# A change to a kernel

A Trainium2 kernel in Tile for eight cores. Each change is traced through the code before it is run; then its result is given, and at the end why.

## The reference

~~~python
import jax, jax.numpy as jnp
from jax import lax
import numpy as np
D_MODEL = 2048
BATCH = 1
SEQ = 1024
DEPTH = 1
N_MIXERS = 3
EXPAND = 2
D_INNER = EXPAND * D_MODEL
CHUNK = 128
A_GROUPS = 8
A_GROUP_DIM = D_INNER // A_GROUPS
B_GROUPS = 8
B_GROUP_DIM = D_INNER // B_GROUPS
POOL_WINDOWS = (2, 4, 8, 16)
C_GROUPS = len(POOL_WINDOWS)
C_GROUP_DIM = D_INNER // C_GROUPS
EPS = 1e-6
kernel_name = "hybrid_gmlp_fnet_pool_encoder"
def _layers_of_kind(kind):
    return len(range(kind, DEPTH, N_MIXERS))
def rmsnorm(x, g):
    xf = x.astype(jnp.float32)
    y = xf * lax.rsqrt(jnp.mean(xf * xf, axis=-1, keepdims=True) + EPS)
    return (y * g.astype(jnp.float32)).astype(x.dtype)
def gmlp_mixer(h, w_in, v_gain, w_s, b_s):
    bsz, seq, _ = h.shape
    z = h @ w_in
    u, v, gate = jnp.split(z, 3, axis=-1)
    u = jax.nn.gelu(u)
    v = rmsnorm(jax.nn.gelu(v), v_gain)
    vc = v.reshape(bsz, seq // CHUNK, CHUNK, A_GROUPS, A_GROUP_DIM)
    sv = jnp.einsum('gpq,bnqgc->bnpgc', w_s, vc) + b_s.T[None, None, :, :, None]
    y = u * sv.reshape(bsz, seq, D_INNER)
    return y, gate
def fourier_mixer(h, w_in, w_mix):
    bsz, seq, _ = h.shape
    z = h @ w_in
    xb, gate = jnp.split(z, 2, axis=-1)
    xg = xb.reshape(bsz, seq, B_GROUPS, B_GROUP_DIM).astype(jnp.float32)
    f = jnp.fft.fft2(xg, axes=(1, 3), norm="ortho").real.astype(xb.dtype)
    y = jnp.einsum('bsgc,gcd->bsgd', f, w_mix).reshape(bsz, seq, D_INNER)
    return y, gate
def pool_mixer(h, w_in, w_mix, scale):
    bsz, seq, _ = h.shape
    z = h @ w_in
    xc, gate = jnp.split(z, 2, axis=-1)
    xg = xc.reshape(bsz, seq, C_GROUPS, C_GROUP_DIM)
    t = jnp.arange(seq)
    pooled = []
    for gi, w in enumerate(POOL_WINDOWS):
        xi = xg[:, :, gi, :].astype(jnp.float32)
        csum = jnp.pad(lax.cumsum(xi, axis=1), ((0, 0), (1, 0), (0, 0)))
        lo = jnp.clip(t - w // 2, 0, seq - 1)
        hi = jnp.clip(t + w - 1 - w // 2, 0, seq - 1)
        wsum = jnp.take(csum, hi + 1, axis=1) - jnp.take(csum, lo, axis=1)
        cnt = (hi - lo + 1).astype(jnp.float32)[None, :, None]
        pooled.append(wsum / cnt - xi)
    p = jnp.stack(pooled, axis=2).astype(xc.dtype)
    y = jnp.einsum('bsgc,gcd->bsgd', p, w_mix).reshape(bsz, seq, D_INNER) * scale
    return y, gate
def setup_float32(seed: int = 0) -> dict:
    key = jax.random.key(0)
    ks = jax.random.split(key, 20)
    na, nb, nc = _layers_of_kind(0), _layers_of_kind(1), _layers_of_kind(2)
    f32 = jnp.float32
    nrm = lambda k, shape, s: jax.random.normal(k, shape, f32) * s
    din = D_MODEL ** -0.5
    dout = D_INNER ** -0.5
    return {
        "x": jax.random.normal(ks[0], (BATCH, SEQ, D_MODEL), f32),
        "a_norm": 1.0 + nrm(ks[1], (na, D_MODEL), 0.05),
        "a_w_in": nrm(ks[2], (na, D_MODEL, 3 * D_INNER), din),
        "a_v_gain": 1.0 + nrm(ks[3], (na, D_INNER), 0.05),
        "a_w_s": nrm(ks[4], (na, A_GROUPS, CHUNK, CHUNK), 0.5 * CHUNK ** -0.5),
        "a_b_s": 1.0 + nrm(ks[5], (na, A_GROUPS, CHUNK), 0.1),
        "a_w_out": nrm(ks[6], (na, D_INNER, D_MODEL), dout),
        "b_norm": 1.0 + nrm(ks[7], (nb, D_MODEL), 0.05),
        "b_w_in": nrm(ks[8], (nb, D_MODEL, 2 * D_INNER), din),
        "b_w_mix": nrm(ks[9], (nb, B_GROUPS, B_GROUP_DIM, B_GROUP_DIM), B_GROUP_DIM ** -0.5),
        "b_w_out": nrm(ks[10], (nb, D_INNER, D_MODEL), dout),
        "c_norm": 1.0 + nrm(ks[11], (nc, D_MODEL), 0.05),
        "c_w_in": nrm(ks[12], (nc, D_MODEL, 2 * D_INNER), din),
        "c_w_mix": nrm(ks[13], (nc, C_GROUPS, C_GROUP_DIM, C_GROUP_DIM), C_GROUP_DIM ** -0.5),
        "c_scale": 1.0 + nrm(ks[14], (nc, D_INNER), 0.1),
        "c_w_out": nrm(ks[15], (nc, D_INNER, D_MODEL), dout),
        "final_norm": 1.0 + nrm(ks[16], (D_MODEL,), 0.05),
    }
def reference_float32(x, a_norm, a_w_in, a_v_gain, a_w_s, a_b_s, a_w_out,
              b_norm, b_w_in, b_w_mix, b_w_out,
              c_norm, c_w_in, c_w_mix, c_scale, c_w_out, final_norm):
    for i in range(DEPTH):
        kind, j = i % N_MIXERS, i // N_MIXERS
        if kind == 0:
            h = rmsnorm(x, a_norm[j])
            y, gate = gmlp_mixer(h, a_w_in[j], a_v_gain[j], a_w_s[j], a_b_s[j])
            w_out = a_w_out[j]
        elif kind == 1:
            h = rmsnorm(x, b_norm[j])
            y, gate = fourier_mixer(h, b_w_in[j], b_w_mix[j])
            w_out = b_w_out[j]
        else:
            h = rmsnorm(x, c_norm[j])
            y, gate = pool_mixer(h, c_w_in[j], c_w_mix[j], c_scale[j])
            w_out = c_w_out[j]
        x = x + (y * jax.nn.silu(gate)) @ w_out
    return rmsnorm(x, final_norm)
_drawn_inputs = setup_float32
def setup_float32(seed=0):
    import zlib
    import numpy as np
    out = dict(_drawn_inputs(seed))
    spreads = {}
    factors = {'a_v_gain': 6.355}
    for name, (base, spread) in spreads.items():
        noise = np.random.default_rng([zlib.crc32(name.encode()), seed]).standard_normal(out[name].shape)
        drawn = base * np.exp(spread * noise) if base else spread * noise
        out[name] = __import__('jax').numpy.asarray(drawn.astype(out[name].dtype))
    for name, factor in factors.items():
        out[name] = (out[name] * factor).astype(out[name].dtype)
    return out
def setup_inputs():
    return {k: jnp.asarray(v).astype(jnp.bfloat16) for k, v in setup_float32(0).items()}
def reference(**inputs):
    out = reference_float32(**{k: v.astype(jnp.float32) for k, v in inputs.items()})
    return jax.tree.map(lambda v: v.astype(jnp.bfloat16), out)
~~~

## The kernel

This version passes the check below.

~~~python
import concourse.tile as tile
from concourse import bass, mybir
from concourse.masks import make_identity
BF = mybir.dt.bfloat16
F32 = mybir.dt.float32
ACT = mybir.ActivationFunctionType
ALU = mybir.AluOpType
GROUP = [list(range(8))]
EPS = 1e-6
D, S, CI, K = 2048, 1024, 4096, 16
G = 512
T = 256
def input_shard_spec():
    c8 = ("core_a", "core_b", "hbm")
    return {
        "a_w_out": (None, None, c8),
        "a_w_s": (None, c8, None, None),
        "a_b_s": (None, c8, None),
        "a_v_gain": (None, c8),
    }
def kernel(tc: tile.TileContext, ins: dict, outs: list) -> None:
    nc = tc.nc
    x, w_in, w_out = ins["x"], ins["a_w_in"], ins["a_w_out"]
    out = outs[0]
    pid = nc.sync.partition_id()
    xr = x[0]
    w3 = w_in[0].rearrange("(k p) c -> p k c", p=128)
    from contextlib import ExitStack
    with ExitStack() as st:
        const = st.enter_context(tc.tile_pool(name="const", bufs=1))
        wp = st.enter_context(tc.tile_pool(name="wp", bufs=1))
        xin = st.enter_context(tc.tile_pool(name="xin", bufs=3))
        work = st.enter_context(tc.tile_pool(name="work", bufs=3))
        gat = st.enter_context(tc.tile_pool(name="gat", bufs=2))
        small = st.enter_context(tc.tile_pool(name="small", bufs=4))
        pm = st.enter_context(tc.tile_pool(name="pm", bufs=4, space=bass.MemoryType.PSUM))
        pt = st.enter_context(tc.tile_pool(name="pt", bufs=2, space=bass.MemoryType.PSUM))
        ps = st.enter_context(tc.tile_pool(name="ps", bufs=2, space=bass.MemoryType.PSUM))
        ident = const.tile([128, 128], BF, name="ident")
        make_identity(nc, ident[:])
        identf = const.tile([128, 128], F32, name="identf")
        make_identity(nc, identf[:])
        mhalf = const.tile([128, 8], F32, name="mhalf")
        nc.vector.memset(mhalf[:], -0.5)
        def rsq(o, i, eps):
            nc.vector.tensor_scalar(o, i, eps, None, ALU.add)
            nc.gpsimd.tensor_tensor(o, o, mhalf[:, 0:o.shape[1]], ALU.pow)
        hT = const.tile([128, K, S], BF, name="hT")
        vg = const.tile([128, 8, G], BF, name="vg")
        ssq = const.tile([128, 8], F32, name="ssq")
        xts = []
        for n in range(2):
            xt = xin.tile([128, D], BF, name="xt")
            nc.sync.dma_start(out=xt[:], in_=xr[n * 128:(n + 1) * 128, :])
            xts.append(xt)
        gr = const.tile([16, 128], BF, name="gr")
        nc.scalar.dma_start(out=gr[:], in_=ins["a_norm"][0].rearrange("(k p) -> k p", p=128))
        vr = const.tile([4, 128], BF, name="vr")
        nc.scalar.dma_start(out=vr[:], in_=ins["a_v_gain"][0].rearrange("(k p) -> k p", p=128))
        wsr = const.tile([128, 128], BF, name="wsr")
        nc.scalar.dma_start(out=wsr[:], in_=ins["a_w_s"][0, 0])
        bb = const.tile([128, 128], BF, name="bb")
        nc.scalar.dma_start(out=bb[:], in_=ins["a_b_s"][0, 0:1, :].to_broadcast([128, 128]))
        wv = wp.tile([128, K, G], BF, name="wv")
        for k in range(0, K, 4):
            nc.sync.dma_start(out=wv[:, k:k + 4, :], in_=w3[:, k:k + 4, bass.ds(pid * G + CI, G)])
        for n in range(2, 8):
            xt = xin.tile([128, D], BF, name="xt")
            nc.sync.dma_start(out=xt[:], in_=xr[n * 128:(n + 1) * 128, :])
            xts.append(xt)
        wu = wp.tile([128, K, G], BF, name="wu")
        wg = wp.tile([128, K, G], BF, name="wg")
        for k in range(0, K, 8):
            nc.sync.dma_start(out=wu[:, k:k + 8, :], in_=w3[:, k:k + 8, bass.ds(pid * G, G)])
        for k in range(0, K, 8):
            nc.sync.dma_start(out=wg[:, k:k + 8, :], in_=w3[:, k:k + 8, bass.ds(pid * G + 2 * CI, G)])
        wo = wp.tile([128, 32, 256], BF, name="wo")
        nc.sync.dma_start(out=wo[:], in_=w_out[0].rearrange("(k p) c -> p k c", p=128))
        xc = wp.tile([128, 8, 256], BF, name="xc")
        nc.sync.dma_start(out=xc[:], in_=xr[:, bass.ds(pid * 256, 256)].rearrange("(n p) c -> p n c", p=128))
        fn = const.tile([128, D], BF, name="fn")
        nc.sync.dma_start(out=fn[:], in_=ins["final_norm"][:].unsqueeze(0).to_broadcast([128, D]))
        tg = pt.tile([128, 1024], BF, name="tp")
        nc.tensor.transpose(tg[:, 0:16], gr[:], ident[0:16, 0:16])
        nc.tensor.transpose(tg[:, 16:20], vr[:], ident[0:4, 0:4])
        nc.tensor.transpose(tg[:, 128:256], wsr[:], ident[:])
        gk = const.tile([128, 20], F32, name="gk")
        nc.vector.tensor_scalar(gk[:], tg[:, 0:20], 1.0, None, ALU.mult)
        vgh = const.tile([128, 4], F32, name="vgh")
        nc.vector.tensor_scalar(vgh[:], tg[:, 16:20], 0.5, None, ALU.mult)
        wsT = const.tile([128, 128], BF, name="wsT")
        nc.vector.tensor_copy(wsT[:], tg[:, 128:256])
        bh = const.tile([128, 128], F32, name="bh")
        nc.vector.tensor_scalar(bh[:], bb[:], 0.5, None, ALU.mult)
        def fold(w):
            for k in range(K):
                nc.vector.tensor_scalar(w[:, k, :], w[:, k, :], gk[:, k:k + 1], None, ALU.mult)
        fold(wv)
        for n in range(8):
            xt = xts[n]
            sq = work.tile([128, D], BF, name="sq", tag="sq", bufs=1)
            s1 = small.tile([128, 1], F32, name="s1")
            nc.scalar.activation(sq[:], xt[:], ACT.Square, scale=float(D) ** -0.5, accum_out=s1[:])
            r1 = small.tile([128, 1], F32, name="r1")
            rsq(r1[:], s1[:], EPS)
            xn = work.tile([128, D], BF, name="xn", tag="xn", bufs=1)
            nc.vector.tensor_scalar(xn[:], xt[:], r1[:], None, ALU.mult)
            for h in range(2):
                tp = pt.tile([128, 1024], BF, name="tp")
                for k in range(8):
                    nc.tensor.transpose(tp[:, k * 128:(k + 1) * 128], xn[:, (h * 8 + k) * 128:(h * 8 + k + 1) * 128], ident[:])
                src = tp[:].rearrange("p (k t) -> p k t", k=8)
                dst = hT[:, h * 8:h * 8 + 8, n * 128:(n + 1) * 128]
                if h == 0:
                    nc.scalar.copy(dst, src)
                else:
                    nc.vector.tensor_copy(dst, src)
            pv = pm.tile([128, G], F32, name="mm")
            for k in range(K):
                nc.tensor.matmul(pv[:], hT[:, k, n * 128:(n + 1) * 128], wv[:, k, :], start=(k == 0), stop=(k == K - 1))
            nc.scalar.activation(vg[:, n, :], pv[:], ACT.Gelu_apprx_tanh)
            sq2 = work.tile([128, G], BF, name="sq2", tag="sq2", bufs=1)
            nc.scalar.activation(sq2[:], vg[:, n, :], ACT.Square, scale=float(CI) ** -0.5, accum_out=ssq[:, n:n + 1])
            if n == 2:
                fold(wu)
            if n == 4:
                fold(wg)
        tq = pt.tile([128, 512], F32, name="tq", tag="tp")
        nc.tensor.transpose(tq[0:8, 0:128], ssq[:], identf[:])
        mine = const.tile([8, 128], F32, name="mine")
        nc.vector.tensor_copy(mine[:], tq[0:8, 0:128])
        every = const.tile([8, 8, 128], F32, name="every")
        with tc.collective(replica_groups=GROUP, shared_outs=[every[:]], sems=1) as cc:
            inc = cc.remote_dma_broadcast_einops(every[:], mine[:], remote_sem=cc.sems[0], repeat="R p f -> S p R f")
            cc.wait_inc(cc.sems[0], inc, acquire=[every[:]])
        rv = const.tile([128, 8], F32, name="rv")
        wsn = const.tile([128, 8, 128], BF, name="wsn")
        def finish_stats():
            tr = pt.tile([128, 512], F32, name="tr", tag="tp")
            for r in range(8):
                nc.tensor.matmul(tr[:, 0:8], every[:, r, :], identf[0:8, 0:8], start=(r == 0), stop=(r == 7))
            rsq(rv[:], tr[:, 0:8], EPS)
            for n in range(8):
                nc.vector.tensor_scalar(wsn[:, n, :], wsT[:], rv[:, n:n + 1], None, ALU.mult)
        first = True
        for b in range(S // T):
            t0 = b * T
            yT = work.tile([128, 4, T], BF, name="yT", tag="yT", bufs=2)
            ugs = []
            for j in range(4):
                pu = pm.tile([128, G], F32, name="mm")
                for k in range(K):
                    nc.tensor.matmul(pu[:, 0:T], wu[:, k, j * 128:(j + 1) * 128], hT[:, k, t0:t0 + T], start=(k == 0), stop=(k == K - 1))
                pg = pm.tile([128, G], F32, name="mm")
                for k in range(K):
                    nc.tensor.matmul(pg[:, 0:T], wg[:, k, j * 128:(j + 1) * 128], hT[:, k, t0:t0 + T], start=(k == 0), stop=(k == K - 1))
                us = work.tile([128, T], BF, name="us", tag="us")
                nc.scalar.activation(us[:], pu[:, 0:T], ACT.Gelu_apprx_tanh)
                th = work.tile([128, T], F32, name="th", tag="th")
                nc.scalar.activation(th[:], pg[:, 0:T], ACT.Tanh, scale=0.5)
                gt = work.tile([128, T], BF, name="gt", tag="gt")
                nc.vector.scalar_tensor_tensor(gt[:], th[:], 1.0, pg[:, 0:T], ALU.add, ALU.mult)
                ug = work.tile([128, T], BF, name="ug", tag="ug", bufs=8)
                nc.vector.tensor_tensor(ug[:], us[:], gt[:], ALU.mult)
                ugs.append(ug)
            if first:
                finish_stats()
                first = False
            for j in range(4):
                pS = ps.tile([128, G], F32, name="pS")
                for c in range(T // 128):
                    n = b * (T // 128) + c
                    nc.tensor.matmul(pS[:, c * 128:(c + 1) * 128], vg[:, n, j * 128:(j + 1) * 128], wsn[:, n, :], start=True, stop=True)
                t1 = work.tile([128, T], F32, name="t1", tag="t1")
                for c in range(T // 128):
                    nc.vector.scalar_tensor_tensor(t1[:, c * 128:(c + 1) * 128], pS[:, c * 128:(c + 1) * 128], vgh[:, j:j + 1], bh[:], ALU.mult, ALU.add)
                nc.vector.tensor_tensor(yT[:, j, :], t1[:], ugs[j][:], ALU.mult)
            ya = gat.tile([128, 8, 4, T], BF, name="ya")
            with tc.collective(replica_groups=GROUP, shared_outs=[ya[:]], sems=1) as cc:
                inc = cc.remote_dma_broadcast_einops(ya[:], yT[:], remote_sem=cc.sems[0], repeat="R p j t -> S p R j t")
                cc.wait_inc(cc.sems[0], inc, acquire=[ya[:]])
            for c in range(T // 128):
                n = b * (T // 128) + c
                po = pt.tile([128, 512], F32, name="po", tag="tp")
                for kk in range(32):
                    nc.tensor.matmul(po[:, 0:256], ya[:, kk // 4, kk % 4, c * 128:(c + 1) * 128], wo[:, kk, :], start=(kk == 0), stop=(kk == 31))
                ob = work.tile([128, 256], BF, name="ob", tag="ob")
                nc.vector.tensor_tensor(ob[:], po[:, 0:256], xc[:, n, :], ALU.add)
                oa = gat.tile([128, 8, 256], BF, name="oa")
                with tc.collective(replica_groups=GROUP, shared_outs=[oa[:]], sems=1) as cc:
                    inc = cc.remote_dma_broadcast_einops(oa[:], ob[:], remote_sem=cc.sems[0], repeat="R p f -> S p R f")
                    cc.wait_inc(cc.sems[0], inc, acquire=[oa[:]])
                of = oa[:].rearrange("p r f -> p (r f)")
                sq3 = work.tile([128, D], BF, name="sq3", tag="sq", bufs=1)
                s3 = small.tile([128, 1], F32, name="s3")
                nc.scalar.activation(sq3[:], of, ACT.Square, scale=float(D) ** -0.5, accum_out=s3[:])
                r3 = small.tile([128, 1], F32, name="r3")
                rsq(r3[:], s3[:], EPS)
                fo = work.tile([128, D], BF, name="fo", tag="xn", bufs=1)
                nc.vector.scalar_tensor_tensor(fo[:], of, r3[:], fn[:], ALU.mult, ALU.mult)
                nc.sync.dma_start(out=out[0, n * 128:(n + 1) * 128, :], in_=fo[:])
~~~

## The check

Each version is built for the chip and then run in the instruction-level simulator with its race detector on. The run must end, and the outputs must be finite and agree with the reference within bounds. A version can fail by a data race, a semaphore race, a deadlock, NaN or inf, wrong values, a read of memory that it has not written, or a refusal by the build. The simulator fills memory that was never written with NaN and refuses most reads of bytes that still belong to an earlier tile. Tile gives a tile its slot at its first write; tiles of one tag take their slots in the order in which the code first writes them, while other ready work may be reordered; a deadlock over slots is found when the kernel is built.

## Change 1, to the kernel above

~~~diff
--- before.py
+++ after.py
@@ -1,15 +1,18 @@
 import concourse.tile as tile
+from contextlib import ExitStack
 from concourse import bass, mybir
 from concourse.masks import make_identity
 BF = mybir.dt.bfloat16
 F32 = mybir.dt.float32
+I32 = mybir.dt.int32
 ACT = mybir.ActivationFunctionType
 ALU = mybir.AluOpType
+PE = mybir.EngineType.PE
 GROUP = [list(range(8))]
 EPS = 1e-6
 D, S, CI, K = 2048, 1024, 4096, 16
 G = 512
-T = 256
+BLOCKS = [(0, 512), (512, 256), (768, 128), (896, 128)]
 def input_shard_spec():
     c8 = ("core_a", "core_b", "hbm")
     return {
@@ -17,185 +20,259 @@
         "a_w_s": (None, c8, None, None),
         "a_b_s": (None, c8, None),
         "a_v_gain": (None, c8),
+        "final_norm": (c8,),
     }
 def kernel(tc: tile.TileContext, ins: dict, outs: list) -> None:
     nc = tc.nc
     x, w_in, w_out = ins["x"], ins["a_w_in"], ins["a_w_out"]
     out = outs[0]
     pid = nc.sync.partition_id()
+    half = nc.sync.snap(pid % 2)
+    row = nc.sync.snap((pid // 2) * 128 + 512)
     xr = x[0]
     w3 = w_in[0].rearrange("(k p) c -> p k c", p=128)
-    from contextlib import ExitStack
     with ExitStack() as st:
         const = st.enter_context(tc.tile_pool(name="const", bufs=1))
         wp = st.enter_context(tc.tile_pool(name="wp", bufs=1))
-        xin = st.enter_context(tc.tile_pool(name="xin", bufs=3))
-        work = st.enter_context(tc.tile_pool(name="work", bufs=3))
-        gat = st.enter_context(tc.tile_pool(name="gat", bufs=2))
+        xin = st.enter_context(tc.tile_pool(name="xin", bufs=4))
+        work = st.enter_context(tc.tile_pool(name="work", bufs=2))
         small = st.enter_context(tc.tile_pool(name="small", bufs=4))
         pm = st.enter_context(tc.tile_pool(name="pm", bufs=4, space=bass.MemoryType.PSUM))
         pt = st.enter_context(tc.tile_pool(name="pt", bufs=2, space=bass.MemoryType.PSUM))
         ps = st.enter_context(tc.tile_pool(name="ps", bufs=2, space=bass.MemoryType.PSUM))
-        ident = const.tile([128, 128], BF, name="ident")
-        make_identity(nc, ident[:])
-        identf = const.tile([128, 128], F32, name="identf")
-        make_identity(nc, identf[:])
-        mhalf = const.tile([128, 8], F32, name="mhalf")
-        nc.vector.memset(mhalf[:], -0.5)
-        def rsq(o, i, eps):
-            nc.vector.tensor_scalar(o, i, eps, None, ALU.add)
-            nc.gpsimd.tensor_tensor(o, o, mhalf[:, 0:o.shape[1]], ALU.pow)
-        hT = const.tile([128, K, S], BF, name="hT")
-        vg = const.tile([128, 8, G], BF, name="vg")
-        ssq = const.tile([128, 8], F32, name="ssq")
-        xts = []
-        for n in range(2):
-            xt = xin.tile([128, D], BF, name="xt")
-            nc.sync.dma_start(out=xt[:], in_=xr[n * 128:(n + 1) * 128, :])
-            xts.append(xt)
+        st.enter_context(tc.manual_schedule(engines={PE, mybir.EngineType.SP}))
+        def load_x(n, halves=1):
+            xt = xin.tile([128, 2064], BF, name="xt")
+            w = D // halves
+            for h in range(halves):
+                nc.sync.dma_start(out=xt[:, h * w:(h + 1) * w], in_=xr[n * 128:(n + 1) * 128, h * w:(h + 1) * w])
+            return xt
+        wv = wp.tile([128, K, G], BF, name="wv", tag="wv")
+        def load_wv(k0, k1):
+            nc.sync.dma_start(out=wv[:, k0:k1, :], in_=w3[:, k0:k1, bass.ds(pid * G + CI, G)])
         gr = const.tile([16, 128], BF, name="gr")
         nc.scalar.dma_start(out=gr[:], in_=ins["a_norm"][0].rearrange("(k p) -> k p", p=128))
-        vr = const.tile([4, 128], BF, name="vr")
-        nc.scalar.dma_start(out=vr[:], in_=ins["a_v_gain"][0].rearrange("(k p) -> k p", p=128))
-        wsr = const.tile([128, 128], BF, name="wsr")
-        nc.scalar.dma_start(out=wsr[:], in_=ins["a_w_s"][0, 0])
-        bb = const.tile([128, 128], BF, name="bb")
-        nc.scalar.dma_start(out=bb[:], in_=ins["a_b_s"][0, 0:1, :].to_broadcast([128, 128]))
-        wv = wp.tile([128, K, G], BF, name="wv")
-        for k in range(0, K, 4):
-            nc.sync.dma_start(out=wv[:, k:k + 4, :], in_=w3[:, k:k + 4, bass.ds(pid * G + CI, G)])
-        for n in range(2, 8):
-            xt = xin.tile([128, D], BF, name="xt")
-            nc.sync.dma_start(out=xt[:], in_=xr[n * 128:(n + 1) * 128, :])
-            xts.append(xt)
+        xts = [load_x(0, 2)]
+        gr2 = const.tile([8, 128], BF, name="gr2")
+        load_wv(0, 4)
+        xts.append(load_x(1))
+        xo = xin.tile([128, D], BF, name="xo", bufs=1)
+        nc.sync.dma_start(out=xo[:, 0:1024], in_=xr[bass.ds(row, 128), bass.ds(half * 1024, 1024)])
+        nc.sync.dma_start(out=xo[:, 1024:D], in_=xr[bass.ds(row, 128), bass.ds(1024 - half * 1024, 1024)])
+        nc.sync.dma_start(out=gr2[:], in_=ins["a_norm"][0, bass.ds(half * 1024, 1024)].rearrange("(k p) -> k p", p=128))
+        load_wv(4, 8)
+        xts.append(load_x(2))
+        load_wv(8, 12)
+        xts.append(load_x(3))
+        load_wv(12, 16)
         wu = wp.tile([128, K, G], BF, name="wu")
         wg = wp.tile([128, K, G], BF, name="wg")
         for k in range(0, K, 8):
             nc.sync.dma_start(out=wu[:, k:k + 8, :], in_=w3[:, k:k + 8, bass.ds(pid * G, G)])
         for k in range(0, K, 8):
             nc.sync.dma_start(out=wg[:, k:k + 8, :], in_=w3[:, k:k + 8, bass.ds(pid * G + 2 * CI, G)])
+        vr = const.tile([4, 128], BF, name="vr")
+        nc.sync.dma_start(out=vr[:], in_=ins["a_v_gain"][0].rearrange("(k p) -> k p", p=128))
+        wsr = const.tile([128, 128], BF, name="wsr")
+        nc.sync.dma_start(out=wsr[:], in_=ins["a_w_s"][0, 0])
+        bb = const.tile([128, 128], BF, name="bb")
+        nc.sync.dma_start(out=bb[:], in_=ins["a_b_s"][0, 0:1, :].to_broadcast([128, 128]))
+        fn = const.tile([128, 256], BF, name="fn")
+        nc.sync.dma_start(out=fn[:], in_=ins["final_norm"][:].unsqueeze(0).to_broadcast([128, 256]))
+        xc = wp.tile([128, 8, 256], BF, name="xc")
+        nc.sync.dma_start(out=xc[:], in_=xr[:, bass.ds(pid * 256, 256)].rearrange("(n p) c -> p n c", p=128))
         wo = wp.tile([128, 32, 256], BF, name="wo")
         nc.sync.dma_start(out=wo[:], in_=w_out[0].rearrange("(k p) c -> p k c", p=128))
-        xc = wp.tile([128, 8, 256], BF, name="xc")
-        nc.sync.dma_start(out=xc[:], in_=xr[:, bass.ds(pid * 256, 256)].rearrange("(n p) c -> p n c", p=128))
-        fn = const.tile([128, D], BF, name="fn")
-        nc.sync.dma_start(out=fn[:], in_=ins["final_norm"][:].unsqueeze(0).to_broadcast([128, D]))
-        tg = pt.tile([128, 1024], BF, name="tp")
+        ident = const.tile([128, 128], BF, name="ident")
+        make_identity(nc, ident[:])
+        mhalf = const.tile([128, 8], F32, name="mhalf")
+        nc.vector.memset(mhalf[:], -0.5)
+        def rsq(o, i):
+            nc.vector.tensor_scalar(o, i, EPS, None, ALU.add)
+            nc.gpsimd.tensor_tensor(o, o, mhalf[0:o.shape[0], 0:o.shape[1]], ALU.pow)
+        hT = const.tile([128, K, 512], BF, name="hT")
+        hT2 = const.tile([128, 4, K, 128], BF, name="hT2")
+        h2v = hT2[:].rearrange("p c (h k) t -> p (c h) k t", h=2)
+        vg = const.tile([128, 8, G], BF, name="vg")
+        ssq = const.tile([128, 8], F32, name="ssq")
+        tg = pt.tile([128, 1024], BF, name="tg", tag="tp")
         nc.tensor.transpose(tg[:, 0:16], gr[:], ident[0:16, 0:16])
-        nc.tensor.transpose(tg[:, 16:20], vr[:], ident[0:4, 0:4])
-        nc.tensor.transpose(tg[:, 128:256], wsr[:], ident[:])
-        gk = const.tile([128, 20], F32, name="gk")
-        nc.vector.tensor_scalar(gk[:], tg[:, 0:20], 1.0, None, ALU.mult)
+        gk = const.tile([128, 16], F32, name="gk")
+        nc.vector.tensor_copy(gk[:], tg[:, 0:16])
+        def normed(xt, rows):
+            xn = work.tile([128, D], BF, name="xn", tag="xn")
+            s1 = small.tile([128, 1], F32, name="s1")
+            nc.scalar.activation(xn[0:rows], xt[0:rows, 0:D], ACT.Square, scale=float(D) ** -0.5, accum_out=s1[0:rows])
+            r1 = small.tile([128, 1], F32, name="r1")
+            rsq(r1[0:rows], s1[0:rows])
+            nc.vector.tensor_scalar(xn[0:rows], xt[0:rows, 0:D], r1[0:rows], None, ALU.mult)
+            return xn
+        def transposed(n):
+            xn = normed(xts[n], 128)
+            for h in range(2):
+                tp = pt.tile([128, 8, 128], BF, name="tp")
+                for k in range(8):
+                    nc.tensor.transpose(tp[:, k, :], xn[:, (h * 8 + k) * 128:(h * 8 + k + 1) * 128], ident[:])
+                nc.vector.tensor_tensor(hT[:, h * 8:h * 8 + 8, n * 128:(n + 1) * 128], tp[:],
+                                        gk[:, h * 8:h * 8 + 8].unsqueeze(2).to_broadcast([128, 8, 128]), ALU.mult)
+        def mm_v(pv, n, k0, k1):
+            for k in range(k0, k1):
+                w = hT[:, k, n * 128:(n + 1) * 128] if n < 4 else hT2[:, n - 4, k, :]
+                nc.tensor.matmul(pv[:], w, wv[:, k, :], start=(k == 0), stop=(k == K - 1))
+        def end_v(pv, n):
+            nc.scalar.activation(vg[:, n, :], pv[:], ACT.Gelu_apprx_tanh)
+            j2 = work.tile([128, G], BF, name="j2", tag="us", bufs=3)
+            nc.scalar.activation(j2[:], vg[:, n, :], ACT.Square, scale=float(CI) ** -0.5, accum_out=ssq[:, n:n + 1])
+        pvs = []
+        for n in range(4):
+            transposed(n)
+            if n == 1:
+                xn = normed(xo, 128)
+                tp = pt.tile([128, 8, 128], BF, name="tp2", tag="tp")
+                for k in range(8):
+                    nc.tensor.transpose(tp[:, k, :], xn[:, k * 128:(k + 1) * 128], ident[:])
+                t3 = pt.tile([128, 1024], BF, name="t3", tag="tp")
+                nc.tensor.transpose(t3[:, 0:8], gr2[:], ident[0:8, 0:8])
+                gk2 = const.tile([128, 8], F32, name="gk2")
+                nc.vector.tensor_copy(gk2[:], t3[:, 0:8])
+                ho = const.tile([128, 8, 128], BF, name="ho")
+                nc.vector.tensor_tensor(ho[:], tp[:], gk2[:].unsqueeze(2).to_broadcast([128, 8, 128]), ALU.mult)
+                with tc.collective(replica_groups=GROUP, shared_outs=[h2v], sems=1) as cc:
+                    inc = cc.remote_dma_broadcast_einops(h2v, ho[:], remote_sem=cc.sems[0], repeat="R p k t -> S p R k t")
+                    cc.wait_inc(cc.sems[0], inc, acquire=[h2v])
+            pvs.append(pm.tile([128, G], F32, name="mm"))
+            for i in range(n):
+                mm_v(pvs[i], i, 4 * n, 4 * n + 4)
+            mm_v(pvs[n], n, 0, 4 * n + 4)
+        for n in range(4):
+            end_v(pvs[n], n)
+        for n in range(4, 8):
+            pv = pm.tile([128, G], F32, name="mm")
+            mm_v(pv, n, 0, K)
+            end_v(pv, n)
+        tg2 = pt.tile([128, 1024], BF, name="tg2", tag="tp")
+        nc.tensor.transpose(tg2[:, 0:4], vr[:], ident[0:4, 0:4])
+        nc.tensor.transpose(tg2[:, 128:256], wsr[:], ident[:])
         vgh = const.tile([128, 4], F32, name="vgh")
-        nc.vector.tensor_scalar(vgh[:], tg[:, 16:20], 0.5, None, ALU.mult)
+        nc.vector.tensor_scalar(vgh[:], tg2[:, 0:4], 0.5, None, ALU.mult)
         wsT = const.tile([128, 128], BF, name="wsT")
-        nc.vector.tensor_copy(wsT[:], tg[:, 128:256])
+        nc.vector.tensor_copy(wsT[:], tg2[:, 128:256])
         bh = const.tile([128, 128], F32, name="bh")
         nc.vector.tensor_scalar(bh[:], bb[:], 0.5, None, ALU.mult)
-        def fold(w):
-            for k in range(K):
-                nc.vector.tensor_scalar(w[:, k, :], w[:, k, :], gk[:, k:k + 1], None, ALU.mult)
-        fold(wv)
-        for n in range(8):
-            xt = xts[n]
-            sq = work.tile([128, D], BF, name="sq", tag="sq", bufs=1)
-            s1 = small.tile([128, 1], F32, name="s1")
-            nc.scalar.activation(sq[:], xt[:], ACT.Square, scale=float(D) ** -0.5, accum_out=s1[:])
-            r1 = small.tile([128, 1], F32, name="r1")
-            rsq(r1[:], s1[:], EPS)
-            xn = work.tile([128, D], BF, name="xn", tag="xn", bufs=1)
-            nc.vector.tensor_scalar(xn[:], xt[:], r1[:], None, ALU.mult)
-            for h in range(2):
-                tp = pt.tile([128, 1024], BF, name="tp")
-                for k in range(8):
-                    nc.tensor.transpose(tp[:, k * 128:(k + 1) * 128], xn[:, (h * 8 + k) * 128:(h * 8 + k + 1) * 128], ident[:])
-                src = tp[:].rearrange("p (k t) -> p k t", k=8)
-                dst = hT[:, h * 8:h * 8 + 8, n * 128:(n + 1) * 128]
-                if h == 0:
-                    nc.scalar.copy(dst, src)
-                else:
-                    nc.vector.tensor_copy(dst, src)
-            pv = pm.tile([128, G], F32, name="mm")
-            for k in range(K):
-                nc.tensor.matmul(pv[:], hT[:, k, n * 128:(n + 1) * 128], wv[:, k, :], start=(k == 0), stop=(k == K - 1))
-            nc.scalar.activation(vg[:, n, :], pv[:], ACT.Gelu_apprx_tanh)
-            sq2 = work.tile([128, G], BF, name="sq2", tag="sq2", bufs=1)
-            nc.scalar.activation(sq2[:], vg[:, n, :], ACT.Square, scale=float(CI) ** -0.5, accum_out=ssq[:, n:n + 1])
-            if n == 2:
-                fold(wu)
-            if n == 4:
-                fold(wg)
-        tq = pt.tile([128, 512], F32, name="tq", tag="tp")
-        nc.tensor.transpose(tq[0:8, 0:128], ssq[:], identf[:])
+        identf = const.tile([128, 128], F32, name="identf")
+        nc.gpsimd.tensor_copy(identf[:], ident[:])
         mine = const.tile([8, 128], F32, name="mine")
-        nc.vector.tensor_copy(mine[:], tq[0:8, 0:128])
         every = const.tile([8, 8, 128], F32, name="every")
-        with tc.collective(replica_groups=GROUP, shared_outs=[every[:]], sems=1) as cc:
-            inc = cc.remote_dma_broadcast_einops(every[:], mine[:], remote_sem=cc.sems[0], repeat="R p f -> S p R f")
-            cc.wait_inc(cc.sems[0], inc, acquire=[every[:]])
         rv = const.tile([128, 8], F32, name="rv")
         wsn = const.tile([128, 8, 128], BF, name="wsn")
-        def finish_stats():
+        def send_stats():
+            tq = pt.tile([128, 512], F32, name="tq", tag="tp")
+            nc.tensor.transpose(tq[0:8, 0:128], ssq[:], identf[:])
+            nc.vector.tensor_copy(mine[:], tq[0:8, 0:128])
+            with tc.collective(replica_groups=GROUP, shared_outs=[every[:]], sems=1) as cc:
+                inc = cc.remote_dma_broadcast_einops(every[:], mine[:], remote_sem=cc.sems[0], repeat="R p f -> S p R f")
+                cc.wait_inc(cc.sems[0], inc, acquire=[every[:]])
+        def take_stats():
             tr = pt.tile([128, 512], F32, name="tr", tag="tp")
             for r in range(8):
                 nc.tensor.matmul(tr[:, 0:8], every[:, r, :], identf[0:8, 0:8], start=(r == 0), stop=(r == 7))
-            rsq(rv[:], tr[:, 0:8], EPS)
+            rsq(rv[:], tr[:, 0:8])
             for n in range(8):
                 nc.vector.tensor_scalar(wsn[:, n, :], wsT[:], rv[:, n:n + 1], None, ALU.mult)
-        first = True
-        for b in range(S // T):
-            t0 = b * T
-            yT = work.tile([128, 4, T], BF, name="yT", tag="yT", bufs=2)
-            ugs = []
-            for j in range(4):
-                pu = pm.tile([128, G], F32, name="mm")
-                for k in range(K):
-                    nc.tensor.matmul(pu[:, 0:T], wu[:, k, j * 128:(j + 1) * 128], hT[:, k, t0:t0 + T], start=(k == 0), stop=(k == K - 1))
-                pg = pm.tile([128, G], F32, name="mm")
-                for k in range(K):
-                    nc.tensor.matmul(pg[:, 0:T], wg[:, k, j * 128:(j + 1) * 128], hT[:, k, t0:t0 + T], start=(k == 0), stop=(k == K - 1))
-                us = work.tile([128, T], BF, name="us", tag="us")
-                nc.scalar.activation(us[:], pu[:, 0:T], ACT.Gelu_apprx_tanh)
+        ya_of = {}
+        def ya(b):
+            if b not in ya_of:
+                if b == 0:
+                    ya_of[0] = wp.tile([128, 8, 4, 512], BF, name="ya0", tag="ya")
+                elif b == 1:
+                    ya_of[1] = wp.tile([128, 8, 4, 256], BF, name="ya1", tag="wv")
+                else:
+                    t = wp.tile([128, 2, 8, 4, 128], BF, name="ya23", tag="ya")
+                    ya_of[2], ya_of[3] = t[:, 0], t[:, 1]
+            return ya_of[b]
+        def moving(k, t0, T):
+            if t0 < 512:
+                return hT[:, k, t0:t0 + T]
+            return hT2[:, (t0 - 512) // 128:(t0 - 512 + T) // 128, k, :]
+        def block(b):
+            t0, T = BLOCKS[b]
+            yT = work.tile([128, 4, 512], BF, name="yT", tag="yT", bufs=1)
+            t1s = {}
+            def spatial():
+                for j in range(4):
+                    pS = ps.tile([128, G], F32, name="pS")
+                    for c in range(T // 128):
+                        n = t0 // 128 + c
+                        nc.tensor.matmul(pS[:, c * 128:(c + 1) * 128], vg[:, n, j * 128:(j + 1) * 128], wsn[:, n, :], start=True, stop=True)
+                    t1 = work.tile([128, T], BF, name="t1", tag="t1", bufs=5)
+                    nc.vector.scalar_tensor_tensor(t1[:].rearrange("p (c q) -> p c q", q=128), pS[:, 0:T].rearrange("p (c q) -> p c q", q=128),
+                                                   vgh[:, j:j + 1], bh[:].unsqueeze(1).to_broadcast([128, T // 128, 128]), ALU.mult, ALU.add)
+                    t1s[j] = t1
+            uts = {}
+            pend = []
+            def tail(j, us, pg):
                 th = work.tile([128, T], F32, name="th", tag="th")
                 nc.scalar.activation(th[:], pg[:, 0:T], ACT.Tanh, scale=0.5)
                 gt = work.tile([128, T], BF, name="gt", tag="gt")
                 nc.vector.scalar_tensor_tensor(gt[:], th[:], 1.0, pg[:, 0:T], ALU.add, ALU.mult)
-                ug = work.tile([128, T], BF, name="ug", tag="ug", bufs=8)
-                nc.vector.tensor_tensor(ug[:], us[:], gt[:], ALU.mult)
-                ugs.append(ug)
-            if first:
-                finish_stats()
-                first = False
+                pend.append((j, us, gt))
+            def close():
+                for j, us, gt in pend:
+                    nc.vector.tensor_tensor(us[:], us[:], t1s[j][:], ALU.mult)
+                    nc.vector.tensor_tensor(yT[:, j, 0:T], us[:], gt[:], ALU.mult)
+                pend.clear()
+            if b > 0:
+                spatial()
             for j in range(4):
-                pS = ps.tile([128, G], F32, name="pS")
-                for c in range(T // 128):
-                    n = b * (T // 128) + c
-                    nc.tensor.matmul(pS[:, c * 128:(c + 1) * 128], vg[:, n, j * 128:(j + 1) * 128], wsn[:, n, :], start=True, stop=True)
-                t1 = work.tile([128, T], F32, name="t1", tag="t1")
-                for c in range(T // 128):
-                    nc.vector.scalar_tensor_tensor(t1[:, c * 128:(c + 1) * 128], pS[:, c * 128:(c + 1) * 128], vgh[:, j:j + 1], bh[:], ALU.mult, ALU.add)
-                nc.vector.tensor_tensor(yT[:, j, :], t1[:], ugs[j][:], ALU.mult)
-            ya = gat.tile([128, 8, 4, T], BF, name="ya")
-            with tc.collective(replica_groups=GROUP, shared_outs=[ya[:]], sems=1) as cc:
-                inc = cc.remote_dma_broadcast_einops(ya[:], yT[:], remote_sem=cc.sems[0], repeat="R p j t -> S p R j t")
-                cc.wait_inc(cc.sems[0], inc, acquire=[ya[:]])
-            for c in range(T // 128):
-                n = b * (T // 128) + c
-                po = pt.tile([128, 512], F32, name="po", tag="tp")
-                for kk in range(32):
-                    nc.tensor.matmul(po[:, 0:256], ya[:, kk // 4, kk % 4, c * 128:(c + 1) * 128], wo[:, kk, :], start=(kk == 0), stop=(kk == 31))
-                ob = work.tile([128, 256], BF, name="ob", tag="ob")
-                nc.vector.tensor_tensor(ob[:], po[:, 0:256], xc[:, n, :], ALU.add)
-                oa = gat.tile([128, 8, 256], BF, name="oa")
-                with tc.collective(replica_groups=GROUP, shared_outs=[oa[:]], sems=1) as cc:
-                    inc = cc.remote_dma_broadcast_einops(oa[:], ob[:], remote_sem=cc.sems[0], repeat="R p f -> S p R f")
-                    cc.wait_inc(cc.sems[0], inc, acquire=[oa[:]])
-                of = oa[:].rearrange("p r f -> p (r f)")
-                sq3 = work.tile([128, D], BF, name="sq3", tag="sq", bufs=1)
-                s3 = small.tile([128, 1], F32, name="s3")
-                nc.scalar.activation(sq3[:], of, ACT.Square, scale=float(D) ** -0.5, accum_out=s3[:])
-                r3 = small.tile([128, 1], F32, name="r3")
-                rsq(r3[:], s3[:], EPS)
-                fo = work.tile([128, D], BF, name="fo", tag="xn", bufs=1)
-                nc.vector.scalar_tensor_tensor(fo[:], of, r3[:], fn[:], ALU.mult, ALU.mult)
-                nc.sync.dma_start(out=out[0, n * 128:(n + 1) * 128, :], in_=fo[:])
+                pu = pm.tile([128, G], F32, name="mm")
+                for k in range(K):
+                    nc.tensor.matmul(pu[:, 0:T], wu[:, k, j * 128:(j + 1) * 128], moving(k, t0, T), start=(k == 0), stop=(k == K - 1))
+                us = work.tile([128, T], BF, name="us", tag="us", bufs=3)
+                nc.scalar.activation(us[:], pu[:, 0:T], ACT.Gelu_apprx_tanh)
+                pg = pm.tile([128, G], F32, name="mm")
+                for k in range(K):
+                    nc.tensor.matmul(pg[:, 0:T], wg[:, k, j * 128:(j + 1) * 128], moving(k, t0, T), start=(k == 0), stop=(k == K - 1))
+                if b == 0 and j == 0:
+                    send_stats()
+                if b == 0 and j == 1:
+                    take_stats()
+                    spatial()
+                tail(j, us, pg)
+                if b > 0 or j > 0:
+                    close()
+            g = ya(b)
+            with tc.collective(replica_groups=GROUP, shared_outs=[g], sems=1) as cc:
+                inc = cc.remote_dma_broadcast_einops(g, yT[:, :, 0:T], remote_sem=cc.sems[0], repeat="R p j t -> S p R j t")
+                cc.wait_inc(cc.sems[0], inc, acquire=[g])
+        def project(n):
+            b = max(i for i in range(4) if BLOCKS[i][0] <= n * 128)
+            g = ya(b)
+            c0 = n * 128 - BLOCKS[b][0]
+            po = pt.tile([128, 512], F32, name="po", tag="tp")
+            for kk in range(32):
+                nc.tensor.matmul(po[:, 0:256], g[:, kk // 4, kk % 4, c0:c0 + 128], wo[:, kk, :], start=(kk == 0), stop=(kk == 31))
+            o32 = work.tile([128, 256], F32, name="o32", tag="o32")
+            nc.vector.tensor_tensor(o32[:], po[:, 0:256], xc[:, n, :], ALU.add)
+            og = work.tile([128, 129], I32, name="og", tag="og")
+            j3 = work.tile([128, 256], BF, name="j3", tag="us", bufs=3)
+            nc.scalar.activation(j3[:], o32[:], ACT.Square, scale=float(D) ** -0.5, accum_out=og[:, 128:129].bitcast(F32))
+            nc.vector.tensor_tensor(og[:, 0:128].bitcast(BF), o32[:], fn[:], ALU.mult)
+            oa = xin.tile([128, 8, 129], I32, name="oa", tag="xt")
+            with tc.collective(replica_groups=GROUP, shared_outs=[oa[:]], sems=1) as cc:
+                inc = cc.remote_dma_broadcast_einops(oa[:], og[:], remote_sem=cc.sems[0], repeat="R p f -> S p R f")
+                cc.wait_inc(cc.sems[0], inc, acquire=[oa[:]])
+            s3 = small.tile([128, 1], F32, name="s3")
+            nc.vector.tensor_reduce(s3[:], oa[:, :, 128:129].bitcast(F32).rearrange("p r o -> p (r o)"), mybir.AxisListType.X, ALU.add)
+            rsq(s3[:], s3[:])
+            fo = xin.tile([128, 8, 256], BF, name="fo", tag="xt")
+            nc.vector.tensor_scalar(fo[:], oa[:, :, 0:128].bitcast(BF), s3[:], None, ALU.mult)
+            nc.sync.dma_start(out=out[0, n * 128:(n + 1) * 128, :], in_=fo[:].rearrange("p r f -> p (r f)"))
+        block(0)
+        block(1)
+        for n in range(4):
+            project(n)
+        block(2)
+        project(4)
+        block(3)
+        for n in range(5, 8):
+            project(n)
~~~

### Trace

1. Hunks in order.
- Header: adds I32, PE, `BLOCKS` (512, 256, 128, 128); shards `final_norm`, so each core holds 256 values.
- Setup: `half`, `row` snapped on sync; `xin` bufs 4, `work` bufs 2; PE and SP in manual order.
- Loads: xt 0..3 (2064 wide), `xo` for an owned 128-row piece, `gr2`, weights, all on sync.
- `hT` shrinks to 512 tokens; `hT2` holds the other 512, filled by a broadcast of `ho`.
- Gain moves from the weights onto `hT`; `fold` goes.
- v matmuls interleave over four `mm` banks.
- Statistics split into `send_stats` and `take_stats`.
- `ya` uses tags "ya" and "wv"; blocks and `project` replace the old loop.
- The output gather carries I32 rows of 129 words; the norm sum is per core, then summed.

2. Token exchange. Core pid loads rows `(pid // 2) * 128 + 512`; pid 0 takes 512, pid 5 takes 768, pid 7 takes 896, which ends at 1024. For half = 1 the columns are 1024.. then 0..; for half = 0 they are 0.. then 1024... The whole row is present for `s1`, and the first eight 128-chunks belong to the core's half. `gr2` starts at `half * 1024`, so gains match. The receiver view `"p c (h k) t -> p (c h) k t"` puts rank R at c = R//2, h = R%2. Rank 5 lands at c = 2, k 8..15. This matches the sender, closed by `hT2[:, n - 4, k, :]`: n = 6 reads tokens 768..895.

3. Are all reads of `hT` written first? At n = 0 `transposed(0)` fills tokens 0..127, then `mm_v(pvs[0], 0, 0, 4)`. At n = 1: pvs[0] k 4..7, pvs[1] k 0..7. At n = 3: pvs[0..2] k 12..15, pvs[3] k 0..15. Each accumulator sees k 0 with start and k 15 with stop, once each, in ascending order. Up to three groups are open together, but each [128, 512] F32 tile is a whole bank, so no start clears another group's bits (the Trainium skill's PSUM page gives the zero region as one bank). Banks: 4 + 2 + 2 = 8.

4. Two-slot tag "tp". At n = 1 the order is tp, tp for `transposed(1)`, then tp2, t3. tp2 is read by the `ho` multiply, which needs `gk2` from t3; both are live at once, which takes exactly two slots, and both earlier tiles are freed by DVE multiplies preceding them. The next "tp" (n = 2) waits at most for the `gk2` copy that frees t3, and the one after it for `ho`'s multiply; neither waits for anything later. The PE order closes without a cycle.

5. Operands. `tensor_tensor(hT[...], tp[:], gk....to_broadcast)` has one PSUM input and one SBUF input, legal for VectorE. GpSimd touches `o`, `mhalf`, `ident`, `identf`, all SBUF. The bf16 transposes write even counts (16, 8, 4, 128) into bf16 tiles. `t1` reads one PSUM tensor with SBUF scalar and in1. `mhalf[0:o.shape[0], ...]` covers all 128 rows.

6. `moving` for t0 = 512, T = 256 returns `hT2[:, 0:2, k, :]`, shape [128, 2, 128], against `pu[:, 0:256]`, two-dimensional. The element counts agree at 256 and both streams run t fastest, so values land at the right columns. Whether the builder demands equal ranks is not printed; this stays a small risk.

7. Block 0 order. PE: pu0, pg0, tq, pu1, pg1, tr, four pS, then j = 2, 3. `pm` holds pu0, pg0, pu1, pg1 at most; pu0 is freed by gelu, pg0 by `tail(0)`. `gt` has two slots and gt0, gt1 both wait for `close()` at j = 1, before gt2. `us` has three slots: us0, us1 pending, and us2 the third. `t1` has five for four. pS needs two slots, each freed by its `t1` write, which waits only for `t1` slots. In later blocks `spatial()` comes first and the previous t1s were consumed by the earlier `close()`. Does anything wait on work later in program order? None found.

8. `yT` has one slot. Block 1's first write waits for block 0's send to finish reading; that send needs no later PE work on any core beyond peers' readiness, and peers' `ya0` slot is fresh.

9. `ya` slots. ya0 is 8·4·512·2 = 32768 bytes. ya1 is 16384 bytes in tag "wv", the same as wv's 16·512·2. All reads of wv (`mm_v` through n = 7) are earlier in PE order than block 1. Could a faster peer write ya1 over a slower core's wv? `shared_outs=[g]` gives the collective the destination, and a collective has ready signals that peers wait for; the slot is granted only after wv's release. ya23 follows ya0: the last ya0 reader is `project(3)`, before `block(2)`. Block 3 writes `t[:, 1]`, disjoint from `t[:, 0]`.

10. `g` for b = 0, 1 is the tile itself, not `tile[:]`, passed to `shared_outs` and the broadcast; the other calls pass an access pattern. Whether the tile object is accepted is not shown. A second unseen signature is `tensor_reduce(..., AxisListType.X, ALU.add)` by position. Neither can be settled from the code.

11. `project`. n = 4 and 5 give b = 1, c0 = 0 and 128; n = 6 gives b = 2; n = 7 gives b = 3, c0 = 0. Calls come after those blocks: `project(4)` after block 2, 5..7 after block 3. Each n is written once, rows n·128.

12. Output packing. og has 129 words: 128 words hold 256 bf16, word 128 holds the F32 sum; both are written before the send. oa is 8·129·4 = 4128 bytes, equal to 2064·2, the xt slot. `s3` sums eight partial means, adds EPS, takes power −1/2; `fo` is `o32·fn·rstd`, with fn the core's own 256 gains. Accumulators are F32. Tag "xt" goes oa0, fo0, oa1, fo1, oa2: oa2 needs oa0 freed by `fo0`, fo2 needs the out DMA of fo0, which is earlier on SP, or oa1 freed by `fo1`. No cycle.

13. Arithmetic. t1 carries the 0.5 of silu through vgh and bh; `gt = (tanh + 1)·gate`. Gain in hT replaces `fold` for wv, wu and wg alike. The bf16 roundings (t1, us in place, og) are of ordinary size.

14. Space per partition: const 53200; wp 4·16384 + 4096 + 32768 = 102400; xin 4·4128 + 4096 = 20608; work 8192 + 3072 + 4096 + 5120 + 4096 + 2048 + 2048 + 1032 = 29704; small 48. Total 205960 of about 208 KiB, leaving about 7 KB, beyond what padding of the few small tiles takes.

15. Weighing. No race, cycle, stale read or wrong index was found. The riskiest new access is peers' writes into wv's old slot, closed by `shared_outs=[g]` with the slot's release. What remains is builder acceptance (tile passed as `g`, rank of the moving operand, positional arguments), a possible refusal. The forecast is a pass.

Verdict before the run: it passes the check (chance of passing: 75 in 100).

### Result

The version passed the check.

## Why change 1 passed

A near version produced NaN or inf:

~~~text
concourse.bass_interp.WorkerFailure: Worker process crashed during simulation: 3 (exit code 1), 7 (exit code 1)
Worker 3 raised bass_rust.NonfiniteError: og_943 has 1 nan elements, 0.0030281007751937986%
(The other workers' errors are in this exception's `raised`, and on stderr.)
~~~

From that version to this one:

~~~diff
--- before.py
+++ after.py
@@ -5,4 +5,5 @@
 BF = mybir.dt.bfloat16
 F32 = mybir.dt.float32
+I32 = mybir.dt.int32
 ACT = mybir.ActivationFunctionType
 ALU = mybir.AluOpType
@@ -253,17 +254,17 @@
             o32 = work.tile([128, 256], F32, name="o32", tag="o32")
             nc.vector.tensor_tensor(o32[:], po[:, 0:256], xc[:, n, :], ALU.add)
-            og = work.tile([128, 258], BF, name="og", tag="og")
+            og = work.tile([128, 129], I32, name="og", tag="og")
             j3 = work.tile([128, 256], BF, name="j3", tag="us", bufs=3)
-            nc.scalar.activation(j3[:], o32[:], ACT.Square, scale=float(D) ** -0.5, accum_out=og[:, 256:258].bitcast(F32))
-            nc.vector.tensor_tensor(og[:, 0:256], o32[:], fn[:], ALU.mult)
-            oa = xin.tile([128, 8, 258], BF, name="oa", tag="xt")
+            nc.scalar.activation(j3[:], o32[:], ACT.Square, scale=float(D) ** -0.5, accum_out=og[:, 128:129].bitcast(F32))
+            nc.vector.tensor_tensor(og[:, 0:128].bitcast(BF), o32[:], fn[:], ALU.mult)
+            oa = xin.tile([128, 8, 129], I32, name="oa", tag="xt")
             with tc.collective(replica_groups=GROUP, shared_outs=[oa[:]], sems=1) as cc:
                 inc = cc.remote_dma_broadcast_einops(oa[:], og[:], remote_sem=cc.sems[0], repeat="R p f -> S p R f")
                 cc.wait_inc(cc.sems[0], inc, acquire=[oa[:]])
             s3 = small.tile([128, 1], F32, name="s3")
-            nc.vector.tensor_reduce(s3[:], oa[:, :, 256:258].bitcast(F32).rearrange("p r o -> p (r o)"), mybir.AxisListType.X, ALU.add)
+            nc.vector.tensor_reduce(s3[:], oa[:, :, 128:129].bitcast(F32).rearrange("p r o -> p (r o)"), mybir.AxisListType.X, ALU.add)
             rsq(s3[:], s3[:])
             fo = xin.tile([128, 8, 256], BF, name="fo", tag="xt")
-            nc.vector.tensor_scalar(fo[:], oa[:, :, 0:256], s3[:], None, ALU.mult)
+            nc.vector.tensor_scalar(fo[:], oa[:, :, 0:128].bitcast(BF), s3[:], None, ALU.mult)
             nc.sync.dma_start(out=out[0, n * 128:(n + 1) * 128, :], in_=fo[:].rearrange("p r f -> p (r f)"))
         block(0)
~~~

The row that `project` gathers mixes bf16 products with one fp32 sum. The place to break is the dtype under which those four bytes travel. In the near version `og` was `[128, 258], BF`, and the sum went into `og[:, 256:258].bitcast(F32)`. Read as bf16, the low half of an fp32 word is an arbitrary 16-bit pattern; where bits 7 to 14 are all ones and a mantissa bit is set it is a NaN, though the fp32 value is finite.

The message fits: one element of `og_943`, and 100/(128·258) = 0.003028 per cent, the printed figure, so the tile was judged as 128 × 258 bf16 elements. Likely the check fired when the broadcast read `og[:]`; the message does not name the instruction.

Now `og` and `oa` are I32, 129 words a row. The broadcast moves integers, to which no NaN test applies, and the typed views appear only at the ends: `og[:, 128:129].bitcast(F32)` and `og[:, 0:128].bitcast(BF)` on write, the matching slices of `oa` on read. 128 words hold 256 bf16, and word 128 holds the sum.

The deciding rule, that finiteness is tested under the dtype in which the read takes the bytes (here `og[:]`, so the tile's own), fits the message. On a chip the same bytes would move either way (not run).

The trace in hindsight. The forecast was right, but step 12, which reached the deciding lines, counted words and slot bytes and never asked why the tile is I32; the NaN hazard of a bf16 carrier went unseen. Step 9, on the reuse of wv's slot, rested on a guess about ready signals.

In step 12 the clause "fo2 needs the out DMA of fo0" holds only if fo2 takes fo0's slot: with four slots in the order oa0, fo0, oa1, fo1, oa2, fo2, the tile oa2 takes oa0's slot and fo2 may take fo0's or oa1's. Step 14's const 53200 recounts to the same figure by raw bytes, 205960 in total, under about 208 KiB.

The pass settles the doubts of steps 6 and 10: the three-dimensional moving operand, the tile passed as `g`, and the positional reduce arguments are accepted.

To carry over. When fp32 values are packed beside bf16 ones in a tile for transfer, check under which dtype the transfer reads them: halves of a finite fp32 word can be bf16 NaNs, and an integer carrier avoids that test.
